# A change to a kernel

A Trainium2 kernel in Tile. Each change is traced through the code before it is run; then its result is given, and at the end why.

## The inputs

From the reference program:

~~~python
D_MODEL = 1024
BATCH = 1
SEQ = 1024
DEPTH = 1
DEC_BATCH = 1
DEC_SEQ = 64
PAST_LEN = 128
CHUNK = 64
PLE_DIM = 256
W_A = D_MODEL
N_BLOCKS_A = 16
BLOCK_A = W_A // N_BLOCKS_A
CONV_W = 4
LRU_C = 8.0
N_HEADS_B = 16
HEAD_DIM = 64
W_B = N_HEADS_B * HEAD_DIM
Q_BLOCK = 128
N_BRANCH = 2
D_IN_TOTAL = 2 * W_A + 4 * W_B + N_HEADS_B + N_BRANCH * D_MODEL
EPS = 1e-6
kernel_name = "hawk_fox_parallel_stream_step"
_drawn_inputs = setup_inputs
def setup_inputs(seed: int = 0) -> dict:
    key = jax.random.key(seed)
    ks = jax.random.split(key, 32)
    f32 = jnp.float32
    nrm = lambda k, shape, s=1.0: (jax.random.normal(k, shape, f32) * s)
    u_a = jax.random.uniform(ks[20], (DEPTH, W_A), f32, minval=0.9, maxval=0.999)
    a0 = u_a ** (1.0 / LRU_C)
    return {
        "x_prompt": nrm(ks[0], (BATCH, SEQ, D_MODEL)),
        "x_sample": nrm(ks[1], (DEC_BATCH, DEC_SEQ, D_MODEL)),
        "p_prompt": nrm(ks[2], (DEPTH, BATCH, SEQ, PLE_DIM)),
        "p_sample": nrm(ks[3], (DEPTH, DEC_BATCH, DEC_SEQ, PLE_DIM)),
        "cache_k": nrm(ks[4], (DEPTH, DEC_BATCH, PAST_LEN, N_HEADS_B, HEAD_DIM)),
        "cache_v": nrm(ks[5], (DEPTH, DEC_BATCH, PAST_LEN, N_HEADS_B, HEAD_DIM)),
        "cache_logf": jax.nn.log_sigmoid(3.0 + nrm(ks[6], (DEPTH, DEC_BATCH, PAST_LEN, N_HEADS_B))),
        "state_h": nrm(ks[7], (DEPTH, DEC_BATCH, W_A), 0.5),
        "state_conv": nrm(ks[8], (DEPTH, DEC_BATCH, CONV_W - 1, W_A)),
        "w_in": nrm(ks[9], (DEPTH, D_MODEL, D_IN_TOTAL), D_MODEL ** -0.5),
        "conv_w": nrm(ks[10], (DEPTH, CONV_W, W_A), 0.5),
        "conv_b": nrm(ks[11], (DEPTH, W_A), 0.01),
        "w_rg_a": nrm(ks[12], (DEPTH, N_BLOCKS_A, BLOCK_A, BLOCK_A), BLOCK_A ** -0.5),
        "b_rg_a": nrm(ks[13], (DEPTH, W_A), 0.01),
        "w_rg_x": nrm(ks[14], (DEPTH, N_BLOCKS_A, BLOCK_A, BLOCK_A), BLOCK_A ** -0.5),
        "b_rg_x": nrm(ks[15], (DEPTH, W_A), 0.01),
        "a_param": jnp.log(a0) - jnp.log1p(-a0),
        "b_f": 3.0 + nrm(ks[16], (DEPTH, N_HEADS_B), 0.5),
        "w_branch": nrm(ks[17], (DEPTH, N_BRANCH, W_A, D_MODEL), W_A ** -0.5),
        "w_o": nrm(ks[18], (DEPTH, D_MODEL, D_MODEL), D_MODEL ** -0.5),
        "g_pre": 1.0 + nrm(ks[19], (DEPTH, D_MODEL), 0.01),
        "g_post": 1.0 + nrm(ks[21], (DEPTH, D_MODEL), 0.01),
        "w_ple_gate": nrm(ks[22], (DEPTH, D_MODEL, D_MODEL), D_MODEL ** -0.5),
        "w_ple_proj": nrm(ks[23], (DEPTH, PLE_DIM, D_MODEL), PLE_DIM ** -0.5),
        "g_ple": 1.0 + nrm(ks[24], (DEPTH, D_MODEL), 0.01),
    }
def setup_inputs(seed=0):
    import zlib
    import numpy as np
    out = dict(_drawn_inputs(seed))
    spreads = {}
    factors = {'cache_logf': 14.419,
     'b_rg_a': 46.096,
     'b_rg_x': 42.548,
     'g_pre': 5.664,
     'g_post': 42.057,
     'g_ple': 64.0,
     'state_conv': 2.946,
     'conv_b': 5.969}
    for name, (base, spread) in spreads.items():
        noise = np.random.default_rng([zlib.crc32(name.encode()), seed]).standard_normal(out[name].shape)
        drawn = base * np.exp(spread * noise) if base else spread * noise
        out[name] = __import__('jax').numpy.asarray(drawn.astype(out[name].dtype))
    for name, factor in factors.items():
        out[name] = (out[name] * factor).astype(out[name].dtype)
    return out
~~~

## The kernel

This version passes the check below. Parts that the changes do not touch are left out, as marked.

~~~python
from collections import deque
import concourse.bass as bass
import concourse.tile as tile
from concourse import mybir
F32 = mybir.dt.float32
F32R = mybir.dt.float32r
AF = mybir.ActivationFunctionType
ALU = mybir.AluOpType
AX = mybir.AxisListType
P = 128
D = 1024
KT = D // P
SEQ = 1024
DEC = 64
T = SEQ + DEC
NBLK = SEQ // P
PAST = 128
NH = 16
HD = 64
NP = NH // 2
PLE = 256
EPS = 1e-6
NEG = -1e30
C_XA, C_GA, C_Q, C_K, C_V, C_GB, C_FL, C_MA, C_MB = (
    0, 1024, 2048, 3072, 4096, 5120, 6144, 6160, 7184)
CH = [(0, 364), (364, 364), (728, 360)]
VCH = [(0, 346), (346, 346), (692, 348)]
W_SC = 1092
GC = 364
LAT_S0, LAT_S1, LAT_T, LAT_V = 2500.0, 3200.0, 2500.0, 1500.0
AHEAD = 4000
WAKE = 32
GA_EARLY = (1, 3, 5)
LN1P = [1.0 / 15, 1.0 / 13, 1.0 / 11, 1.0 / 9, 1.0 / 7, 1.0 / 5, 1.0 / 3]
class Pool:
    def __init__(self, tc, **kw):
        self.guard = tc.tile_pool(**kw)
        self.pool = self.guard.__enter__()
    def tile(self, *a, **kw):
        return self.pool.tile(*a, **kw)
    def close(self):
        self.guard.__exit__(None, None, None)
def hybrid_step(tc, a, o):
    nc = tc.nc
    PSUM = bass.MemoryType.PSUM
    act, dve, pool, pe, sp = nc.scalar, nc.vector, nc.gpsimd, nc.tensor, nc.sync
    def sb(name, bufs=1, side=None):
        kw = {"side": side} if side else {}
        return Pool(tc, name=name, bufs=bufs, reuse_waits="tile", **kw)
    def ps(name, bufs=1):
        return Pool(tc, name=name, bufs=bufs, space=PSUM, reuse_waits="tile")
    def f(ap):
        return ap.bitcast(F32)
    def copy_act(out, in_, scale=1.0):
        act.activation(out=out, in_=in_, func=AF.Copy, scale=scale)
    def sub(eng, out, in0, in1):
        eng.tensor_tensor(out=out, in0=in0, in1=in1, op=ALU.subtract)
    dram = Pool(tc, name="dram", bufs=1, space=bass.MemoryType.DRAM)
    d_rows = dram.tile([NH, 6, SEQ], F32, name="d_rows")
    d_cs = dram.tile([2, NH, PAST + DEC], F32, name="d_cs")
    d_ma = dram.tile([KT, P, T], F32, name="d_ma")
    d_mb = dram.tile([KT, P, T], F32, name="d_mb")
    d_y = dram.tile([NP, P, T], F32, name="d_y")
    d_gb = dram.tile([KT, P, T], F32, name="d_gb")
    d_ga = dram.tile([KT, P, T], F32, name="d_ga")
    d_mix = dram.tile([KT, P, T], F32, name="d_mix")
    cst = sb("cst")
    warm = cst.tile([P, 1], F32, name="warm")
    dve.memset(warm[:, :], 1.0)
    act.activation(out=warm[:, :], in_=warm[:, :], func=AF.Sqrt)
    ident = cst.tile([P, P], F32, name="ident")
# ... lines 72 to 74 left out
    mask = cst.tile([P, P], F32, name="mask")
# ... lines 76 to 78 left out
    mask_s = cst.tile([P, PAST + DEC], F32, name="mask_s")
# ... lines 80 to 84 left out
    head_of = cst.tile([2, P], F32, name="head_of")
# ... lines 86 to 90 left out
    ones = cst.tile([P, PAST + DEC], F32, name="ones")
    pool.memset(ones[:, :], 1.0)
    vt = cst.tile([P, 96], F32, name="vt")
    sp4 = cst.tile([P, KT], F32, name="sp4")
    nsp8 = cst.tile([P, KT], F32, name="nsp8")
    fin = cst.tile([P, 8, KT], F32, name="fin")
    small = sb("small", bufs=2)
    def tiny(n, name, w=1, tag=None):
        return small.tile([P, w], F32, name=name, tag=tag or name)[:n, :]
    def rstd_of(ss, out, scale, tmp=None):
        n = ss.shape[0]
        v, y, t = tmp or [tiny(n, f"r_{c}") for c in "vyt"]
        dve.tensor_scalar(out=v, in0=ss, scalar1=scale, scalar2=EPS, op0=ALU.mult, op1=ALU.add)
        act.activation(out=y, in_=v, func=AF.Sqrt)
        dve.reciprocal(out=y, in_=y)
        dve.tensor_tensor(out=t, in0=y, in1=y, op=ALU.mult)
        dve.tensor_tensor(out=t, in0=t, in1=v, op=ALU.mult)
        dve.tensor_scalar(out=t, in0=t, scalar1=-0.5, scalar2=1.5, op0=ALU.mult, op1=ALU.add)
        dve.tensor_tensor(out=out, in0=y, in1=t, op=ALU.mult)
    def half_log1p_exp_neg_abs(pl, x, w, name):
        e, s, q = (pl.tile([P, w], F32, name=f"{name}_{k}")[:, :] for k in "esq")
# ... lines 112 to 122 left out
    def three(out, ah, al, bh, bl, start, stop):
        pe.matmul(out, ah, bh, start=start, stop=False)
        pe.matmul(out, ah, bl, start=False, stop=False)
        pe.matmul(out, al, bh, start=False, stop=stop)
    def passes(out, pairs):
        for i, ((ah, al), (bh, bl)) in enumerate(pairs):
            three(out, ah, al, bh, bl, i == 0, i == len(pairs) - 1)
    def passes_half(out, pairs):
        n = len(pairs)
        for i, (xhl, (bh, bl)) in enumerate(pairs):
            if i == 0:
                pe.matmul(out, xhl, bh, start=True, stop=False)
            pe.matmul(out[:DEC, :], xhl[:, :DEC], bl, start=False, stop=False)
            if i > 0:
                pe.matmul(out, xhl, bh, start=False, stop=(i == n - 1))
    def panel_steps(pl, wh, wl, xs, evac, chunks=CH):
        for c, (t0, n) in enumerate(chunks):
            acc = pl.tile([P, 512], F32, name="acc", tag="acc")
            for k in range(KT):
                three(acc[:, :n], wh[:, k, :], wl[:, k, :], xs[k][0][:, t0:t0 + n], xs[k][1][:, t0:t0 + n],
                      k == 0, k == KT - 1)
                if k == KT - 1:
                    evac(c, t0, n, acc[:, :n])
                yield
    def run(steps):
        for _ in steps:
            pass
# ... lines 150 to 153 left out
    wpool = sb("wpool", bufs=2)
# ... lines 155 to 167 left out
    def choose():
        if qk_left and may_project[0](qk_left[0]) and len(gates) <= n_gates - 2:
            p = qk_left.popleft()
            ks, qs_ = (w_in[:, c + p * P:c + (p + 1) * P] for c in (C_K, C_Q))
            return [(ks, ("k", p)), (qs_, ("q", p))]
        if gates:
            src, dst = gates.popleft()
            return [(src, ("r", dst))]
        if not qk_left and later:
            return [later.popleft()]
        return []
    def fetch(src, tag):
        raw = wpool.tile([P, KT, P], F32, name="wraw")
        tc.keep_in_program_order(sp.dma_start(raw[:, :, :], src.rearrange("(k p) n -> p k n", p=P)))
        ahead.append([tag, raw, None])
    chosen = deque()
    def look_ahead():
        while len(ahead) < 2:
            if not chosen:
                chosen.extend(choose())
            if not chosen:
                return
            fetch(*chosen.popleft())
    def split_next(eng):
        if ahead and ahead[0][2] is None:
            raw = ahead[0][1]
            wh = wpool.tile([P, KT, P], F32R, name="wh")
            wl = wpool.tile([P, KT, P], F32R, name="wl")
            copy_act(wh[:, :, :], raw[:, :, :])
            sub(eng, wl[:, :, :], raw[:, :, :], f(wh[:, :, :]))
            ahead[0][2] = (wh, wl)
    def panel(eng=None):
        look_ahead()
        if not ahead:
            return None
        split_next(eng or dve)
        tag, _, w = ahead.popleft()
        look_ahead()
        split_next(eng or dve)
        return tag, w
    def spill(dst, t0, n, z):
        s = wpool.tile([P, GC], F32, name="st")
        copy_act(s[:, :n], z)
        act.dma_start(dst[:, t0:t0 + n], s[:, :n])
    mm = ps("mm", bufs=2)
    xpool = sb("xpool")
    XH = [xpool.tile([P, 4, T], F32R, name=f"xh{g}") for g in range(2)]
    XL = [xpool.tile([P, 4, T], F32R, name=f"xl{g}") for g in range(2)]
    xs = [(XH[k // 4][:, k % 4, :], XL[k // 4][:, k % 4, :]) for k in range(KT)]
# ... lines 217 to 220 left out
    fl = flp.tile([P, NBLK + 1, NH], F32, name="fl")
    lp = flp.tile([P, NH], F32, name="lp")
    g_pre = p1.tile([P, D], F32, name="g_pre")
    bf = p1.tile([P, NH], F32, name="bf")
    x_src = [(a["x_prompt"][b * P:(b + 1) * P, :], P, b * P) for b in range(NBLK)]
    x_src.append((a["x_sample"], DEC, SEQ))
    wvh = p1.tile([P, KT, 1040], F32R, name="wvh")
    wvl = p1.tile([P, KT, 1040], F32R, name="wvl")
    wf_raw = p1.tile([P, KT, NH], F32, name="wf_raw")
    xsl = p1.tile([P, KT, P], F32R, name="xsl")
    x_in = []
    x_nm = {}
    def load_x(b):
        src, n, _ = x_src[b]
        t = p1.tile([P, D], F32, name="x_in", tag="x_in", bufs=2)
        sp.dma_start(t[:n, :], src)
        x_in.append(t)
    raws = {}
    def load_wv(k):
        if k in (3, 4):
            raw = wpool.tile([P, KT, P], F32, name="wraw").rearrange("p k n -> p (k n)")
        else:
            raw = p1.tile([P, D], F32, name="wv_raw", tag="wv_raw", bufs=3)
        sp.dma_start(raw[:, :], w_in[k * P:(k + 1) * P, C_V:C_V + D])
        raws[k] = raw
    def split_wv(k):
        raw = raws.pop(k)
        copy_act(wvh[:, k, :D], raw[:, :])
        c = VCH[-1][0] if k else 0
        if k:
            sub(dve, wvl[:, k, :c], raw[:, :c], f(wvh[:, k, :c]))
        sub(pool, wvl[:, k, c:D], raw[:, c:], f(wvh[:, k, c:D]))
    def square_x(b):
        _, n, t0 = x_src[b]
        x = x_in[b]
        xn = p1.tile([P, D], F32, name="xn", tag="xn", bufs=1)
        ss = tiny(n, "ss")
        act.activation(out=xn[:n, :], in_=x[:n, :], func=AF.Square, accum_out=ss)
        x_nm[b] = xn, ss
    def rstd_x(b):
        r = tiny(x_src[b][1], "r_r")
        rstd_of(x_nm[b][1], r, 1.0 / D)
        x_nm[b] = x_nm[b][0], r
    def scale_x(b):
        _, n, _ = x_src[b]
        x = x_in[b]
        xn, r = x_nm[b]
        for c in (slice(0, D // 2), slice(D // 2, D)):
            dve.scalar_tensor_tensor(out=xn[:n, c], in0=x[:n, c], scalar=r, in1=g_pre[:n, c],
                                     op0=ALU.mult, op1=ALU.mult)
        x_nm[b] = xn
    def norm_x(b):
        square_x(b)
        rstd_x(b)
        scale_x(b)
    def turn_x(b):
        _, n, t0 = x_src[b]
        xn = x_nm.pop(b)
        for g in range(2):
            tp = p1t.tile([P, 4, P], F32, name="tp", tag="tp")
# ... lines 281 to 298 left out
    wake = p1t.tile([P, 512], F32, name="wake", tag="tp")
    for _ in range(WAKE):
# ... lines 301 to 320 left out
    vec = p1.tile([96, P], F32, name="vec")
# ... lines 322 to 326 left out
    V_CW, V_CB, V_BA, V_BX, V_AP, V_H0, V_HIST = 0, 32, 40, 48, 56, 64, 72
    pool.memset(fl[:, NBLK, :], 0.0)
    def weights(k, c):
        c0, w = VCH[c]
        return wvh[:, k, c0:c0 + w], wvl[:, k, c0:c0 + w]
    def evac_v(b, c, acc):
        _, n, t0 = x_src[b]
# ... lines 334 to 336 left out
        v_sb = p1.tile([P, VCH[-1][1]], F32, name="v_sb", tag="v_sb", bufs=2)
        copy_act(v_sb[:n, :wv], acc[:n, :wv])
        if b == NBLK:
            lo = p1.tile([DEC, VCH[-1][1]], F32, name="v_lo", tag="v_lo", bufs=1)
# ... lines 341 to 347 left out
    pair = [[p1v.tile([P, 512], F32, name="vacc", tag="vacc") for _ in VCH]]
    pair.append([p1v.tile([P, 512], F32, name="vacc", tag="vacc"),
                 mm.tile([P, 512], F32, name="acc", tag="acc"), mm.tile([P, 512], F32, name="acc", tag="acc")])
    def rows(b, ks):
        for k in ks:
            xh, xl = (t[:, b * P:(b + 1) * P] for t in xs[k])
            for p in range(3):
                for c, (_, w) in enumerate(VCH):
                    wh, wl = weights(k, c)
                    pe.matmul(pair[b][c][:, :w], xl if p == 2 else xh, wl if p == 1 else wh,
                              start=(k == 0 and p == 0), stop=(k == KT - 1 and p == 2))
# ... lines 359 to 374 left out
    for b in range(2, NBLK + 1):
        _, n, t0 = x_src[b]
# ... lines 377 to 380 left out
        for c, (_, w) in enumerate(VCH):
            acc = p1v.tile([P, 512], F32, name="vacc", tag="vacc")
# ... lines 383 to 390 left out
        if b == 2:
            vt_p = p1t.tile([P, 4, P], F32, name="vt_p", tag="tp")
# ... lines 393 to 399 left out
    tri = p1b.tile([P, P], F32, name="tri")
# ... lines 401 to 405 left out
    hl = half_log1p_exp_neg_abs(p1b, fl2, nfl, "ls")
    lf = p1b.tile([P, NBLK + 1, NH], F32, name="lf")
# ... lines 408 to 412 left out
    def gate_panel():
        (_, dst), w = panel()
        run(panel_steps(mm, *w, xs, lambda c, t0, n, z: spill(dst, t0, n, z)))
    gate_panel()
    nb = NBLK * NH
    cum_p = p1t.tile([P, 512], F32, name="cum_p", tag="tp")
    pe.matmul(cum_p[:, :nb], tri[:, :], lf2[:, :nb], start=True, stop=True)
    tot_p = p1v.tile([P, 512], F32, name="tot_p", tag="vacc")
    pe.matmul(tot_p[:, :nb], ones[:, :P], lf2[:, :nb], start=True, stop=True)
    cs_p = p1v.tile([P, 512], F32, name="cs_p", tag="vacc")
    pe.matmul(cs_p[:, :NH], tri[:, :], lp[:, :], start=True, stop=True)
    cs_p2 = p1v.tile([P, 512], F32, name="cs_p2", tag="vacc")
    pe.matmul(cs_p2[:DEC, :NH], ones[:, :DEC], lp[:, :], start=True, stop=False)
    pe.matmul(cs_p2[:DEC, :NH], tri[:DEC, :DEC], lf[:DEC, NBLK, :], start=False, stop=True)
    off = p1b.tile([P, NBLK, NH], F32, name="off")
# ... lines 428 to 430 left out
    cum = p1b.tile([P, NBLK, NH], F32, name="cum")
    cum2 = cum.rearrange("p b h -> p (b h)")
    dve.tensor_tensor(out=cum2, in0=cum_p[:, :nb], in1=off.rearrange("p b h -> p (b h)"), op=ALU.add)
    cs = p1b.tile([P, 2, NH], F32, name="cs")
# ... lines 435 to 437 left out
    for half in range(2):
        ct = p1t.tile([P, 512], F32, name="ct", tag="tp")
        for j in range(4):
            pe.transpose(ct[:NH, j * P:(j + 1) * P], cum[:, half * 4 + j, :], ident[:, :])
        cr = p1b.tile([NH, 6, 512], F32R, name="cr", tag="cr", bufs=2)
# ... lines 443 to 449 left out
    cs_t = p1v.tile([P, 512], F32, name="cs_t", tag="vacc")
    pe.transpose(cs_t[:NH, :PAST], cs[:, 0, :], ident[:, :])
    pe.transpose(cs_t[:NH, PAST:PAST + DEC], cs[:DEC, 1, :], ident[:DEC, :DEC])
    cs_r = p1b.tile([NH, 2, PAST + DEC], F32, name="cs_r")
# ... lines 454 to 458 left out
    neg = p1b.tile([P, KT], F32, name="neg")
# ... lines 460 to 471 left out
    qs = p2.tile([P, P], F32, name="qs")
    pool.memset(qs[:, :], 0.0)
    diag = [tuple(p2.tile([P, 512], F32R, name=f"diag{i}{s}") for s in "hl") for i in range(2)]
# ... lines 475 to 481 left out
    def spent(ns):
        now[0] += ns
    def project_k(p):
        for j in range(2):
            h = 2 * p + j
            t = {n: p2.tile([P, SEQ], F32R, name=n, tag=n, bufs=3) for n in ("q1", "q2", "k1", "k2")}
# ... lines 488 to 490 left out
        k_t[p] = p2.tile([P, T], F32, name="k_t", tag="k_t", bufs=1)
        def evac(c, t0, n, z):
            m = min(n, SEQ - t0)
            copy_act(k_t[p][:, t0:t0 + n], z)
            for j in range(2):
                t, zj = heads[2 * p + j], z[j * HD:(j + 1) * HD, :m]
                copy_act(t["k1"][:HD, t0:t0 + m], zj)
                sub(dve, t["k2"][:HD, t0:t0 + m], zj, f(t["k1"][:HD, t0:t0 + m]))
            if c == len(CH) - 1:
                for j in range(2):
                    t = heads[2 * p + j]
                    sp.dma_start(f(t["k1"][HD:, :]), f(t["k1"][:HD, :]))
        return evac
    def project_q(p):
        def evac(c, t0, n, z):
            m = min(n, SEQ - t0)
            for j in range(2):
                t, zj = heads[2 * p + j], z[j * HD:(j + 1) * HD, :m]
                copy_act(t["q1"][:HD, t0:t0 + m], zj, HD ** -0.5)
                dve.scalar_tensor_tensor(out=t["q1"][HD:, t0:t0 + m], in0=zj, scalar=HD ** -0.5,
                                         in1=f(t["q1"][:HD, t0:t0 + m]), op0=ALU.mult, op1=ALU.subtract)
            if m < n:
                for j in range(2):
                    js = slice(j * HD, (j + 1) * HD)
                    copy_act(qs[js, js], z[js, m:n], HD ** -0.5)
            if c == len(CH) - 1:
                for j in range(2):
                    t = heads[2 * p + j]
                    sp.dma_start(f(t["q2"][:HD, :]), f(t["q1"][:HD, :]))
                qk_at[p] = now[0] + 5000.0
# ... lines 521 to 541 left out
    def load_v(p):
        raw = p2.tile([P, NBLK, P], F32, name="v_raw", tag="v_raw", bufs=1)
        sp.dma_start(raw[:, :, :], o["v_prompt"][:, p * P:(p + 1) * P].rearrange("(b q) d -> q b d", q=P))
        for j in range(2):
            vv = p2.tile([P, NBLK, 2, HD], F32R, name="vv", tag="vv", bufs=3)
            src = raw[:, :, j * HD:(j + 1) * HD]
            pool.tensor_copy(vv[:, :, 0, :], src)
            sub(pool, vv[:, :, 1, :], src, f(vv[:, :, 0, :]))
            heads_v[2 * p + j] = vv
    heads_v = {}
    smp = {}
    def load_sample(p):
        cols = slice(p * P, (p + 1) * P)
        L = PAST + DEC
        t = {n: p2.tile(s, F32, name=n, tag=n, bufs=1) for n, s in
             (("kc", [P, P]), ("vc", [P, P]), ("vn", [DEC, P]), ("ckr", [2, L]), ("cqr", [1, P]))}
        sp.dma_start(t["kc"][:, :], a["cache_k"][:, cols])
        sp.dma_start(t["vc"][:, :], a["cache_v"][:, cols])
        sp.dma_start(t["vn"][:, :], o["v_sample"][:, cols])
        sp.dma_start(t["ckr"][:, :], d_cs[1, 2 * p:2 * p + 2, :])
        sp.dma_start(t["cqr"].rearrange("o (h t) -> o h t", h=2), d_cs[0:1, 2 * p:2 * p + 2, PAST:])
        smp[p] = t
    def scores(h, q2, par, pr):
# ... lines 565 to 569 left out
        s = p2s.tile([P, 1024 if big else 512], F32, name="s2" if big else "s1", tag="s2" if big else "s1")
# ... lines 571 to 596 left out
    def turn(u, g, q2, pr):
        tp = p2t.tile([P, 512], F32, name="tp2", tag="tp2")
# ... lines 599 to 604 left out
        else:
            th = p2.tile([P, 512], F32R, name="th", tag="th", bufs=2)
            tl = p2.tile([P, 512], F32R, name="tl", tag="tl", bufs=2)
# ... lines 608 to 616 left out
    def values(u, g, h, q2):
        vv = heads_v[h]
        if g == 0:
            pvs[u] = p2v.tile([P, 512], F32, name="pv", tag="pv")
# ... lines 621 to 629 left out
        if g == q2:
            lo = p2.tile([HD, 256], F32, name="lo", tag="lo", bufs=1)
            y = p2.tile([HD, 256], F32, name="y", tag="y", bufs=2)
# ... lines 633 to 636 left out
    def keys_out(p, g):
        bs = range(4 * g, min(4 * g + 4, NBLK + 1))
        tp = p2t.tile([P, 512], F32, name="tpk", tag="tp2")
        st = p2.tile([P, 512], F32, name="k_st", tag="k_st", bufs=1)
# ... lines 641 to 652 left out
    LS = PAST + DEC
    def sample_keys(p):
        t = smp[p]
        t["ks"] = p2.tile([P, LS], F32, name="ks", tag="ks", bufs=1)
        tp = p2t.tile([P, 512], F32, name="tps", tag="tp2")
        pe.transpose(tp[:, :P], t["kc"][:, :], ident[:, :])
        spent(109.0)
        copy_act(t["ks"][:, :PAST], tp[:, :P])
        pool.tensor_copy(t["ks"][:, PAST:], k_t[p][:, SEQ:])
    def sample_scores(p):
        t = smp[p]
        s = p2s.tile([P, 512], F32, name="s1", tag="s1")
# ... lines 665 to 672 left out
        pr = t["pr"] = p2.tile([P, LS], F32, name="prs", tag="prs", bufs=1)
# ... lines 674 to 676 left out
    def sample_turn(p):
        t = smp[p]
        pr = t["pr"]
        tp = p2t.tile([P, 512], F32, name="tps2", tag="tp2")
        pe.transpose(tp[:, :P], pr[:, :PAST], ident[:, :])
        pe.transpose(tp[:DEC, P:2 * P], pr[:, PAST:], ident[:, :])
        spent(218.0)
        pt = t["pt"] = p2.tile([P, 2, P], F32, name="pts", tag="pts", bufs=1)
        copy_act(pt[:, 0, :], tp[:, :P])
        copy_act(pt[:DEC, 1, :], tp[:DEC, P:2 * P])
    def sample_values(p):
        t = smp.pop(p)
        pv = p2v.tile([P, 512], F32, name="pvs", tag="pv")
        pe.matmul(pv[:, :P], t["vc"][:, :], t["pt"][:, 0, :], start=True, stop=False)
        pe.matmul(pv[:, :P], t["vn"][:, :], t["pt"][:DEC, 1, :], start=False, stop=True)
        spent(440.0)
        ys = p2.tile([P, DEC], F32, name="ys", tag="ys", bufs=1)
        for j in range(2):
            js = slice(j * HD, (j + 1) * HD)
            dve.tensor_copy(ys[js, :], pv[js, js])
        sp.dma_start(d_y[p][:, SEQ:], ys[:, :])
    units = [(h, q2) for h in range(NH) for q2 in (0, 3, 1, 2)]
    U = len(units)
    UP = 8
# ... lines 701 to 745 left out
    def go(step):
        kind, x, i = step
        if kind == "s":
            h, q2 = units[x]
            big = q2 >= 2
            if i == 0:
                prs[x] = [p2.tile([P, 1024 if big else 512], F32, name="pb" if big else "pm",
# ... lines 753 to 777 left out
        else:
            sample_values(x)
            v_free[0] = now[0] + LAT_V
            if x + 1 < NP:
                load_sample(x + 1)
        if kind in ("t", "ko", "sk", "st"):
            t_free.popleft()
            t_free.append(now[0] + LAT_T)
            due[step] = now[0] + LAT_T
        done.add(step)
    def buffers_free(p):
        return p == 0 or all(x in done for x in (("s", UP * (p - 1) + 3, 1), ("ss", p - 1, 0), ("ko", p - 1, 2)))
    may_project[0] = lambda p: p == 0 or ("s", UP * (p - 1), 0) in done
    load_v(0)
    load_sample(0)
    fill = filler()
    while s_q or t_q or v_q:
        best = None
        for q in (s_q, v_q, t_q):
            if q:
                at = ready(q[0])
                if at is not None and at <= now[0]:
                    best = q
                    break
        if best is not None:
            go(best.popleft())
        elif not next(fill, False):
            at, best = min((r, i) for i, r in ((i, ready(q[0])) for i, q in enumerate((s_q, v_q, t_q)) if q)
                           if r is not None)
            now[0] = max(now[0], at)
    run(fill)
    p2v.close()
    p2t.close()
    p2s.close()
    p2.close()
    mm.close()
    mm = ps("mm8", bufs=8)
    ypool = sb("ypool", side="right")
    ya = [(ypool.tile([P, T], F32R, name=f"yah{k}"), ypool.tile([P, T], F32R, name=f"yal{k}")) for k in range(KT)]
    p3 = sb("p3")
    xps, us, gws = {}, {}, {}
    def cv(v, k):
        return vt[:, v + k:v + k + 1]
    def recur_in(k):
        raw = wpool.tile([P, GC], F32, name="st")[:, :2 * P].rearrange("p (i n) -> p i n", i=2)
        gh = p3.tile([P, 2, P], F32R, name="g_h")
        gl = p3.tile([P, 2, P], F32R, name="g_l")
        pool.memset(raw[:, :, :], 0.0)
        for i, name in enumerate(("w_rg_a", "w_rg_x")):
            for j in range(2):
                js = slice(j * HD, (j + 1) * HD)
                sp.dma_start(raw[js, i, js], a[name][2 * k + j])
        xp = p3.tile([P, W_SC + 3], F32, name="xp")
        pool.memset(xp[:, 0:3], 0.0)
        pool.memset(xp[:, W_SC + 2:W_SC + 3], 0.0)
        hist = vt[:, V_HIST:V_HIST + 24].rearrange("p (j k) -> p j k", k=KT)
        pool.tensor_copy(xp[:, SEQ + 3:SEQ + 6], hist[:, :, k])
        def evac(c, t0, n, z):
            m = min(n, SEQ - t0)
            copy_act(xp[:, t0 + 3:t0 + 3 + m], z[:, :m])
            if m < n:
                copy_act(xp[:, SEQ + 6:SEQ + 6 + DEC], z[:, m:n])
        tag, w = panel()
        assert tag == ("x", k)
        run(panel_steps(mm, *w, xs, evac))
        xps[k] = xp, raw, gh, gl
    def convolve(k):
        xp, raw, gh, gl = xps.pop(k)
        copy_act(gh[:, :, :], raw[:, :, :])
        sub(pool, gl[:, :, :], raw[:, :, :], f(gh[:, :, :]))
        pool.tensor_copy(fin[:, 0:3, k], xp[:, SEQ:SEQ + 3])
        pool.tensor_copy(fin[:, 3:6, k], xp[:, W_SC - 1:W_SC + 2])
        u = p3.tile([P, W_SC], F32, name="u")
        dve.tensor_scalar(out=u[:, :], in0=xp[:, 0:W_SC], scalar1=cv(V_CW, k), scalar2=cv(V_CB, k),
                          op0=ALU.mult, op1=ALU.add)
        for tap in range(1, 4):
            dve.scalar_tensor_tensor(out=u[:, :], in0=xp[:, tap:tap + W_SC], scalar=cv(V_CW + tap * KT, k),
                                     in1=u[:, :], op0=ALU.mult, op1=ALU.add)
        uh = p3.tile([P, W_SC], F32R, name="uh")
        ul = p3.tile([P, W_SC], F32R, name="ul", tag="ul")
        copy_act(uh[:, :], u[:, :])
        sub(dve, ul[:, :], u[:, :], f(uh[:, :]))
        us[k], gws[k] = (u, uh, ul), (gh, gl)
    def recur(k):
        col = slice(k, k + 1)
        (u, uh, ul), (gh, gl) = us.pop(k), gws.pop(k)
        r = p3.tile([P, W_SC], F32, name="r")
        x = p3.tile([P, W_SC], F32, name="x")
        for i, dst, bias in ((1, x, V_BX), (0, r, V_BA)):
            for c in range(3):
                cs_ = slice(c * GC, (c + 1) * GC)
                acc = mm.tile([P, 512], F32, name="gacc", tag="acc")
                three(acc[:, :GC], gh[:, i, :], gl[:, i, :], uh[:, cs_], ul[:, cs_], True, True)
                act.activation(out=dst[:, cs_], in_=acc[:, :GC], func=AF.Sigmoid, bias=cv(bias, k))
        e = p3.tile([P, W_SC], F32, name="e")
        act.activation(out=e[:, :], in_=r[:, :], func=AF.Exp, scale=nsp8[:, col])
        act.activation(out=r[:, :], in_=r[:, :], func=AF.Tanh, scale=sp4[:, col])
        pool.tensor_tensor(out=x[:, :], in0=x[:, :], in1=u[:, :], op=ALU.mult)
        q = p3.tile([P, W_SC], F32, name="q")
        act.activation(out=q[:, :], in_=r[:, :], func=AF.Sqrt)
        dve.scalar_tensor_tensor(out=r[:, :], in0=e[:, :], scalar=1.0, in1=r[:, :], op0=ALU.add, op1=ALU.mult)
        dve.tensor_scalar(out=r[:, :], in0=r[:, :], scalar1=-1.0, scalar2=1.0, op0=ALU.mult, op1=ALU.add)
        dve.scalar_tensor_tensor(out=q[:, :], in0=e[:, :], scalar=1.0, in1=q[:, :], op0=ALU.add, op1=ALU.mult)
        dve.tensor_tensor(out=x[:, :], in0=x[:, :], in1=q[:, :], op=ALU.mult)
        pool.memset(r[:, SEQ:SEQ + 3], 0.0)
        pool.tensor_copy(x[:, SEQ + 2:SEQ + 3], cv(V_H0, k))
        dve.tensor_tensor_scan(out=e[:, :], data0=r[:, :], data1=x[:, :], initial=0.0, op0=ALU.mult, op1=ALU.add)
        pool.tensor_copy(fin[:, 6, col], e[:, SEQ - 1:SEQ])
        pool.tensor_copy(fin[:, 7, col], e[:, W_SC - 2:W_SC - 1])
        states[k] = e
    states, silus = {}, {}
    def own_gate(k):
        sg = silus[k] = p3.tile([P, T], F32, name="sg")
        def evac(c, t0, n, z):
            c_ = slice(t0, t0 + n)
            act.activation(out=sg[:, c_], in_=z, func=AF.Sigmoid)
            dve.tensor_tensor(out=sg[:, c_], in0=z, in1=sg[:, c_], op=ALU.mult)
        if k in GA_EARLY:
            sp.dma_start(sg[:, :], d_ga[k])
            for t0, n in CH:
                s = wpool.tile([P, GC], F32, name="st")
                act.activation(out=s[:, :n], in_=sg[:, t0:t0 + n], func=AF.Sigmoid)
                dve.tensor_tensor(out=sg[:, t0:t0 + n], in0=s[:, :n], in1=sg[:, t0:t0 + n], op=ALU.mult)
            return
        tag, w = panel()
        assert tag == ("g", k)
        run(panel_steps(mm, *w, xs, evac))
    def recur_out(k):
        e, sg = states.pop(k), silus.pop(k)
        dve.tensor_tensor(out=sg[:, :SEQ], in0=e[:, :SEQ], in1=sg[:, :SEQ], op=ALU.mult)
        dve.tensor_tensor(out=sg[:, SEQ:], in0=e[:, SEQ + 3:SEQ + 3 + DEC], in1=sg[:, SEQ:], op=ALU.mult)
        copy_act(ya[k][0][:, :], sg[:, :])
        sub(dve, ya[k][1][:, :], sg[:, :], f(ya[k][0][:, :]))
    class Held:
        def __init__(self, want, xs):
            got, self.w = panel()
            assert got == want
            self.xs = xs
            self.accs = [mm.tile([P, 512], F32, name="held", tag="acc") for _ in CH]
        def part(self, ks, evac=None):
            for c, (t0, n) in enumerate(CH):
                for k in ks:
                    three(self.accs[c][:, :n], self.w[0][:, k, :], self.w[1][:, k, :],
                          self.xs[k][0][:, t0:t0 + n], self.xs[k][1][:, t0:t0 + n], k == 0, k == KT - 1)
                if evac:
                    evac(c, t0, n, self.accs[c][:, :n])
    recur_in(0)
    convolve(0)
    for k in range(KT - 1):
        recur_in(k + 1)
        with tc.high_priority(AHEAD):
            convolve(k + 1)
        with tc.high_priority(AHEAD):
            recur(k)
        own_gate(k)
        recur_out(k)
    k = KT - 1
    own_gate(k)
    with tc.high_priority(AHEAD):
        recur(k)
    recur_out(k)
    first = [Held(("a", 0), ya)]
    first[0].part(range(k))
    first.append(Held(("a", 1), ya))
    first[1].part(range(k))
    p3.close()
    xpool.close()
    ybpool = sb("ybpool")
    yb = [tuple(ybpool.tile([P, T], F32R, name=f"yb{i}{k}") for i in "hl") for k in range(KT)]
    p4 = sb("p4", bufs=2)
    def branch_b(k):
        t = p4.tile([P, T], F32, name="yb_in")
        z = p4.tile([P, T], F32, name="gb_in")
        s = p4.tile([P, T], F32, name="gb_s", bufs=1)
        sp.dma_start(t[:, :], d_y[k])
        sp.dma_start(z[:, :], d_gb[k])
        act.activation(out=s[:, :], in_=z[:, :], func=AF.Sigmoid)
        pool.tensor_tensor(out=t[:, :], in0=t[:, :], in1=z[:, :], op=ALU.mult)
        dve.tensor_tensor(out=t[:, :], in0=t[:, :], in1=s[:, :], op=ALU.mult)
        h, l = yb[k]
        copy_act(h[:, :], t[:, :])
        sub(dve, l[:, :], t[:, :], f(h[:, :]))
    def gate_in(pl, src):
        g = pl.tile([P, T], F32, name="gate", tag="gate", bufs=2)
        sp.dma_start(g[:, :], src)
        act.activation(out=g[:, :], in_=g[:, :], func=AF.Sigmoid)
        return g
    g_next = gate_in(p4, d_ma[0])
    for of in range(KT):
# ... lines 967 to 969 left out
        def evac_a(c, t0, n, z):
            s = wpool.tile([P, GC], F32, name="st")
            dve.tensor_tensor(out=s[:, :n], in0=z, in1=g[:, t0:t0 + n], op=ALU.mult)
            sp.dma_start(d_mix[of][:, t0:t0 + n], s[:, :n])
        if of < 2:
            first[of].part([KT - 1], evac_a)
        else:
            tag, w = panel()
            assert tag == ("a", of)
            run(panel_steps(mm, *w, ya, evac_a))
        branch_b(of)
        if of == 2:
            ft_p = mm.tile([P, 512], F32, name="ft_p", tag="acc")
            pe.transpose(ft_p[:64, :P], fin.rearrange("p s k -> p (s k)"), ident[:, :])
            ft = p4.tile([64, P], F32, name="ft", bufs=1)
            dve.tensor_copy(ft[:, :], ft_p[:64, :P])
            at = 0
            for name, n in (("conv_prompt", 24), ("conv_sample", 24), ("h_prompt", 8), ("h_sample", 8)):
                sp.dma_start(o[name], ft[at:at + n, :])
                at += n
    p4.close()
    ypool.close()
    NQ = 4
    QW = D // NQ
    wq0 = sb("wq0", side="right")
    mxpool = sb("mxpool", side="right")
    p5 = sb("p5")
    mix = [tuple(mxpool.tile([P, T], F32R, name=f"mx{i}{of}") for i in "hl") for of in range(KT)]
    def mix_in(of):
        g = gate_in(p5, d_mb[of])
        m = p5.tile([P, T], F32, name="ma_in", tag="ma_in", bufs=2)
        sp.dma_start(m[:, :], d_mix[of])
        return g, m
    def quarter(pl, raws, src, q):
        wh = pl.tile([P, KT, QW], F32R, name="wqh", tag="wqh")
        wl = pl.tile([P, KT, QW], F32R, name="wql", tag="wql")
        for i in range(2):
            ks_ = slice(4 * i, 4 * i + 4)
            raw = raws.tile([P, KT, P], F32, name="wraw", tag="wraw", bufs=2).rearrange("p (k a) n -> p k (a n)", a=2)
            sp.dma_start(raw, src[4 * i * P:(4 * i + 4) * P, q * QW:(q + 1) * QW].rearrange("(k p) n -> p k n", p=P))
            copy_act(wh[:, ks_, :], raw)
            sub(dve, wl[:, ks_, :], raw, f(wh[:, ks_, :]))
        return wh, wl
    m_next = mix_in(0)
    wo = []
    for of in range(KT):
# ... lines 1016 to 1018 left out
        def evac_b(c, t0, n, z):
            s = wpool.tile([P, GC], F32, name="st")
            c_ = slice(t0, t0 + n)
            dve.tensor_tensor(out=s[:, :n], in0=z, in1=g[:, c_], op=ALU.mult)
            dve.tensor_tensor(out=s[:, :n], in0=s[:, :n], in1=ma_[:, c_], op=ALU.add)
            copy_act(mix[of][0][:, c_], s[:, :n])
            sub(dve, mix[of][1][:, c_], s[:, :n], f(mix[of][0][:, c_]))
        tag, w = panel()
        assert tag == ("b", of)
# ... lines 1028 to 1038 left out
    hs = [hpool.tile([P, D], F32, name=f"h{b}") for b in range(NBLK + 1)]
    ssq = hpool.tile([P, NBLK + 1, NQ], F32, name="ssq")
    pool.memset(ssq[DEC:, NBLK, :], 1.0)
    rs6 = hpool.tile([P, 4, NBLK + 1], F32, name="rs6")
    g_post = hpool.tile([P, D], F32, name="g_post")
    sp.dma_start(g_post[:, :], a["g_post"].partition_broadcast(P))
    wo.append(quarter(wq, p6, a["w_o"], 1))
    mxs = p6.tile([P, KT, P], F32R, name="mxs")
# ... lines 1047 to 1051 left out
    def load_pin(b):
        _, n, t0 = x_src[b]
        pin = pins[b] = tpool.tile([P, PLE], F32, name="pe_in", tag="pe_in", bufs=2)
        sp.dma_start(pin[:n, :], a["p_prompt"][t0:t0 + n, :] if b < NBLK else a["p_sample"])
    def turn_h(b, pl, psum):
        n = x_src[b][1]
        pin = pins.pop(b)
        th = pl.tile([P, 10, P], F32R, name="hth", tag="hth")
        tl = pl.tile([P, 10, P], F32R, name="htl", tag="htl")
        for g in range(3):
            ks_ = range(4 * g, min(4 * g + 4, 10))
            tp = psum.tile([P, 4, P], F32, name="tp7", tag="acc")
# ... lines 1064 to 1073 left out
    def rstd_post(b0, b1):
        v, y, t, r = (rs6[:, i, b0:b1] for i in range(4))
        dve.tensor_reduce(out=r, in_=ssq[:, b0:b1, :], axis=AX.X, op=ALU.add)
        rstd_of(r, r, 1.0 / D, (v, y, t))
    x_res = {}
    def load_res(b, pl):
        src, n, _ = x_src[b]
        x = x_res[b] = pl.tile([P, D], F32, name="x6", tag="x6")
        sp.dma_start(x[:n, :], src)
    def post_norm(b):
        n = x_src[b][1]
        hb, x = hs[b][:n, :], x_res.pop(b)
        dve.scalar_tensor_tensor(out=hb, in0=hb, scalar=rs6[:n, 3, b:b + 1], in1=g_post[:n, :],
                                 op0=ALU.mult, op1=ALU.mult)
        dve.tensor_tensor(out=hb, in0=hb, in1=x[:n, :], op=ALU.add)
# ... lines 1089 to 1092 left out
    for q in range(NQ):
# ... lines 1094 to 1102 left out
        for b in range(NBLK + 1):
            _, n, t0 = x_src[b]
            acc = mm.tile([P, 512], F32, name="acc6", tag="acc")
# ... lines 1106 to 1110 left out
            else:
                passes_half(acc[:, :QW], [(mxs[:, k, :], pairs[k]) for k in range(KT)])
                lo = p6.tile([DEC, QW], F32, name="lo6")
                copy_act(lo[:, :], acc[DEC:, :QW])
                dve.tensor_tensor(out=hs[b][:n, qc], in0=acc[:n, :QW], in1=lo[:, :], op=ALU.add)
            jk = p6.tile([P, QW], F32, name="junk", tag="junk", bufs=1)
# ... lines 1117 to 1131 left out
    pr_raw = p7.tile([P, 2, D], F32, name="pr_raw", bufs=1)
    wph = p7.tile([P, 2, D], F32R, name="wph", bufs=1)
    wpl = p7.tile([P, 2, D], F32R, name="wpl", bufs=1)
# ... lines 1135 to 1138 left out
    g_ple = p7.tile([P, D], F32, name="g_ple", bufs=1)
    sp.dma_start(g_ple[:, :], a["g_ple"].partition_broadcast(P))
    load_res(B7[3], p7)
    def product(b, acc, k0, pairs):
        th, tl = ops[b]
        _, n, _ = x_src[b]
        if n == P:
            passes(acc, [((th[:, k0 + k, :], tl[:, k0 + k, :]), w) for k, w in enumerate(pairs)])
            return acc
        passes_half(acc, [(th[:, k0 + k, :], w) for k, w in enumerate(pairs)])
        lo = p7.tile([DEC, QW], F32, name="lo7")
        copy_act(lo[:, :], acc[DEC:, :])
        dve.tensor_tensor(out=lo[:, :], in0=acc[:n, :], in1=lo[:, :], op=ALU.add)
        return lo
    def gate_q(b, ple, q):
        n = x_src[b][1]
        acc = mm.tile([P, 512], F32, name="acc7", tag="acc")
        z = product(b, acc[:, :QW], 0, [(wg[q][0][:, k, :], wg[q][1][:, k, :]) for k in range(KT)])
        act.activation(out=ple[:n, q * QW:(q + 1) * QW], in_=z[:n, :], func=AF.Sigmoid)
    def proj_q(b, ple, q):
        n = x_src[b][1]
        qc = slice(q * QW, (q + 1) * QW)
        acc = mm.tile([P, 512], F32, name="acc7p", tag="acc")
        z = product(b, acc[:, :QW], KT, [(wph[:, k, qc], wpl[:, k, qc]) for k in range(2)])
        return lambda: dve.tensor_tensor(out=ple[:n, qc], in0=z[:n, :], in1=ple[:n, qc], op=ALU.mult)
    def y_out(b):
        _, n, t0 = x_src[b]
        return o["y_prompt"][t0:t0 + n, :] if b < NBLK else o["y_sample"]
    def finish(b, ple):
        n = x_src[b][1]
        pb = ple[:n, :]
        for q in range(NQ):
            proj_q(b, ple, q)()
        jk = p7.tile([P, D], F32, name="junk7", bufs=1)
        ss, r = tiny(n, "ss"), tiny(n, "r_r")
        act.activation(out=jk[:n, :], in_=pb, func=AF.Square, accum_out=ss)
        rstd_of(ss, r, 1.0 / D)
        dve.scalar_tensor_tensor(out=pb, in0=pb, scalar=r, in1=g_ple[:n, :], op0=ALU.mult, op1=ALU.mult)
        dve.tensor_tensor(out=pb, in0=pb, in1=hs[b][:n, :], op=ALU.add)
        sp.dma_start(y_out(b), pb)
    ples = [None] * len(B7)
    for i7, b in enumerate(B7[:-1]):
        ples[i7] = p7.tile([P, D], F32, name="ple")
# ... lines 1182 to 1195 left out
    ple = p7.tile([P, D], F32, name="ple")
    pg = p7.tile([P, D], F32, name="junk7", bufs=1)
    ss4 = p7.tile([P, NQ], F32, name="ss4")
    times = [proj_q(b, ple, q) for q in range(NQ)]
    for q in range(NQ):
# ... lines 1201 to 1204 left out
        sq = p7.tile([P, QW], F32, name="lo7s", bufs=1)
# ... lines 1206 to 1225 left out
_VIEWS = {
# ... lines 1227 to 1233 left out
_OUTS = [
# ... lines 1235 to 1242 left out
def kernel(**inputs):
# ... lines 1244 to 1247 left out
    arrays, ins, outs = {}, {}, {}
    for name, shape in _VIEWS.items():
        x = _np.ascontiguousarray(inputs[name]).reshape(shape)
        arrays[f"in_{name}"] = x
        ins[name] = nc.dram_tensor(f"in_{name}", shape, mybir.dt.from_np(x.dtype), kind="ExternalInput").ap()
    for name, shape, _ in _OUTS:
        outs[name] = nc.dram_tensor(f"out_{name}", shape, F32, kind="ExternalOutput").ap()
# ... lines 1255 to 1259 left out
~~~

## The check

Each version is built for the chip and then run in the instruction-level simulator with its race detector on. The run must end, and the outputs must be finite and agree with the reference within bounds. A version can fail by a data race, a semaphore race, a deadlock, NaN or inf, wrong values, a read of memory that it has not written, or a refusal by the build. The simulator fills memory that was never written with NaN and refuses most reads of bytes that still belong to an earlier tile. Tile gives a tile its slot at its first write; tiles of one tag take their slots in the order in which the code first writes them, while other ready work may be reordered; a deadlock over slots is found when the kernel is built.

## Change 1, to the kernel above

~~~diff
--- before.py
+++ after.py
@@ -813,11 +813,21 @@
     mm.close()
     mm = ps("mm8", bufs=8)
     ypool = sb("ypool", side="right")
-    ya = [(ypool.tile([P, T], F32R, name=f"yah{k}"), ypool.tile([P, T], F32R, name=f"yal{k}")) for k in range(KT)]
+    def room_y(pl, k):
+        return tuple(pl.tile([P, T if k < 5 or (k, i) == (5, "h") else W_SC], F32R, name=f"ya{i}{k}") for i in "hl")
+    ya = [room_y(ypool, k) for k in range(5)]
+    early = sb("early", side="right")
+    lent = {n: early.tile([P, T if n == "sg" else W_SC], F32, name=f"{n}_e") for n in ("sg", "q", "u", "e", "x", "r")}
     p3 = sb("p3")
-    xps, us, gws = {}, {}, {}
+    xps, us, gws, sig, eq, silus, outs = {}, {}, {}, {}, {}, {}, {}
     def cv(v, k):
         return vt[:, v + k:v + k + 1]
+    lent_k = (1, 3, 5)
+    held = []
+    def room(name, k):
+        t = lent[name] if k in lent_k else p3.tile([P, T if name == "sg" else W_SC], F32, name=name)
+        held.append(t)
+        return t[:, :]
     def recur_in(k):
         raw = wpool.tile([P, GC], F32, name="st")[:, :2 * P].rearrange("p (i n) -> p i n", i=2)
         gh = p3.tile([P, 2, P], F32R, name="g_h")
@@ -839,75 +849,92 @@
                 copy_act(xp[:, SEQ + 6:SEQ + 6 + DEC], z[:, m:n])
         tag, w = panel()
         assert tag == ("x", k)
-        run(panel_steps(mm, *w, xs, evac))
         xps[k] = xp, raw, gh, gl
+        return panel_steps(mm, *w, xs, evac)
+    def chunk(steps):
+        for _ in range(KT):
+            next(steps)
     def convolve(k):
         xp, raw, gh, gl = xps.pop(k)
         copy_act(gh[:, :, :], raw[:, :, :])
         sub(pool, gl[:, :, :], raw[:, :, :], f(gh[:, :, :]))
         pool.tensor_copy(fin[:, 0:3, k], xp[:, SEQ:SEQ + 3])
         pool.tensor_copy(fin[:, 3:6, k], xp[:, W_SC - 1:W_SC + 2])
-        u = p3.tile([P, W_SC], F32, name="u")
-        dve.tensor_scalar(out=u[:, :], in0=xp[:, 0:W_SC], scalar1=cv(V_CW, k), scalar2=cv(V_CB, k),
+        u = room("u", k)
+        dve.tensor_scalar(out=u, in0=xp[:, 0:W_SC], scalar1=cv(V_CW, k), scalar2=cv(V_CB, k),
                           op0=ALU.mult, op1=ALU.add)
         for tap in range(1, 4):
-            dve.scalar_tensor_tensor(out=u[:, :], in0=xp[:, tap:tap + W_SC], scalar=cv(V_CW + tap * KT, k),
-                                     in1=u[:, :], op0=ALU.mult, op1=ALU.add)
+            dve.scalar_tensor_tensor(out=u, in0=xp[:, tap:tap + W_SC], scalar=cv(V_CW + tap * KT, k),
+                                     in1=u, op0=ALU.mult, op1=ALU.add)
+        us[k], gws[k] = u, (gh, gl)
+    def split_u(k):
+        u = us[k]
         uh = p3.tile([P, W_SC], F32R, name="uh")
         ul = p3.tile([P, W_SC], F32R, name="ul", tag="ul")
-        copy_act(uh[:, :], u[:, :])
-        sub(dve, ul[:, :], u[:, :], f(uh[:, :]))
-        us[k], gws[k] = (u, uh, ul), (gh, gl)
-    def recur(k):
-        col = slice(k, k + 1)
+        copy_act(uh[:, :], u)
+        sub(dve, ul[:, :], u, f(uh[:, :]))
+        us[k] = u, uh, ul
+    def gate(k):
         (u, uh, ul), (gh, gl) = us.pop(k), gws.pop(k)
-        r = p3.tile([P, W_SC], F32, name="r")
-        x = p3.tile([P, W_SC], F32, name="x")
+        x, r = room("x", k), room("r", k)
         for i, dst, bias in ((1, x, V_BX), (0, r, V_BA)):
             for c in range(3):
                 cs_ = slice(c * GC, (c + 1) * GC)
                 acc = mm.tile([P, 512], F32, name="gacc", tag="acc")
                 three(acc[:, :GC], gh[:, i, :], gl[:, i, :], uh[:, cs_], ul[:, cs_], True, True)
                 act.activation(out=dst[:, cs_], in_=acc[:, :GC], func=AF.Sigmoid, bias=cv(bias, k))
-        e = p3.tile([P, W_SC], F32, name="e")
-        act.activation(out=e[:, :], in_=r[:, :], func=AF.Exp, scale=nsp8[:, col])
-        act.activation(out=r[:, :], in_=r[:, :], func=AF.Tanh, scale=sp4[:, col])
-        pool.tensor_tensor(out=x[:, :], in0=x[:, :], in1=u[:, :], op=ALU.mult)
-        q = p3.tile([P, W_SC], F32, name="q")
-        act.activation(out=q[:, :], in_=r[:, :], func=AF.Sqrt)
-        dve.scalar_tensor_tensor(out=r[:, :], in0=e[:, :], scalar=1.0, in1=r[:, :], op0=ALU.add, op1=ALU.mult)
-        dve.tensor_scalar(out=r[:, :], in0=r[:, :], scalar1=-1.0, scalar2=1.0, op0=ALU.mult, op1=ALU.add)
-        dve.scalar_tensor_tensor(out=q[:, :], in0=e[:, :], scalar=1.0, in1=q[:, :], op0=ALU.add, op1=ALU.mult)
-        dve.tensor_tensor(out=x[:, :], in0=x[:, :], in1=q[:, :], op=ALU.mult)
+        pool.tensor_tensor(out=x, in0=x, in1=u, op=ALU.mult)
+        sig[k] = x, r
+    def decay(k):
+        x, r = sig[k]
+        col = slice(k, k + 1)
+        e = room("e", k)
+        act.activation(out=e, in_=r, func=AF.Exp, scale=nsp8[:, col])
+        act.activation(out=r, in_=r, func=AF.Tanh, scale=sp4[:, col])
+        eq[k] = e
+    def root(k):
+        q = room("q", k)
+        act.activation(out=q, in_=sig[k][1], func=AF.Sqrt)
+        eq[k] = eq[k], q
+    def state(k):
+        col = slice(k, k + 1)
+        (x, r), (e, q) = sig.pop(k), eq.pop(k)
+        dve.scalar_tensor_tensor(out=r, in0=e, scalar=1.0, in1=r, op0=ALU.add, op1=ALU.mult)
+        dve.tensor_scalar(out=r, in0=r, scalar1=-1.0, scalar2=1.0, op0=ALU.mult, op1=ALU.add)
+        dve.scalar_tensor_tensor(out=q, in0=e, scalar=1.0, in1=q, op0=ALU.add, op1=ALU.mult)
+        dve.tensor_tensor(out=x, in0=x, in1=q, op=ALU.mult)
         pool.memset(r[:, SEQ:SEQ + 3], 0.0)
         pool.tensor_copy(x[:, SEQ + 2:SEQ + 3], cv(V_H0, k))
-        dve.tensor_tensor_scan(out=e[:, :], data0=r[:, :], data1=x[:, :], initial=0.0, op0=ALU.mult, op1=ALU.add)
+        dve.tensor_tensor_scan(out=e, data0=r, data1=x, initial=0.0, op0=ALU.mult, op1=ALU.add)
         pool.tensor_copy(fin[:, 6, col], e[:, SEQ - 1:SEQ])
         pool.tensor_copy(fin[:, 7, col], e[:, W_SC - 2:W_SC - 1])
-        states[k] = e
-    states, silus = {}, {}
+        sg = silus.pop(k)
+        y = outs[k] = sg if k not in lent_k else r if k < 5 else p3.tile([P, W_SC + 3], F32, name="xp")[:, :W_SC]
+        eng = dve if k == KT - 1 else pool
+        eng.tensor_tensor(out=y[:, :SEQ], in0=e[:, :SEQ], in1=sg[:, :SEQ], op=ALU.mult)
+        eng.tensor_tensor(out=y[:, SEQ:T], in0=e[:, SEQ + 3:SEQ + 3 + DEC], in1=sg[:, SEQ:T], op=ALU.mult)
+    def split_y(k):
+        y = outs.pop(k)[:, :T]
+        copy_act(ya[k][0][:, :T], y)
+        sub(dve, ya[k][1][:, :T], y, f(ya[k][0][:, :T]))
     def own_gate(k):
-        sg = silus[k] = p3.tile([P, T], F32, name="sg")
+        sg = silus[k] = room("sg", k)
         def evac(c, t0, n, z):
             c_ = slice(t0, t0 + n)
             act.activation(out=sg[:, c_], in_=z, func=AF.Sigmoid)
             dve.tensor_tensor(out=sg[:, c_], in0=z, in1=sg[:, c_], op=ALU.mult)
         if k in GA_EARLY:
-            sp.dma_start(sg[:, :], d_ga[k])
-            for t0, n in CH:
-                s = wpool.tile([P, GC], F32, name="st")
-                act.activation(out=s[:, :n], in_=sg[:, t0:t0 + n], func=AF.Sigmoid)
-                dve.tensor_tensor(out=sg[:, t0:t0 + n], in0=s[:, :n], in1=sg[:, t0:t0 + n], op=ALU.mult)
-            return
+            sp.dma_start(sg[:, :T], d_ga[k])
+            return None
         tag, w = panel()
         assert tag == ("g", k)
-        run(panel_steps(mm, *w, xs, evac))
-    def recur_out(k):
-        e, sg = states.pop(k), silus.pop(k)
-        dve.tensor_tensor(out=sg[:, :SEQ], in0=e[:, :SEQ], in1=sg[:, :SEQ], op=ALU.mult)
-        dve.tensor_tensor(out=sg[:, SEQ:], in0=e[:, SEQ + 3:SEQ + 3 + DEC], in1=sg[:, SEQ:], op=ALU.mult)
-        copy_act(ya[k][0][:, :], sg[:, :])
-        sub(dve, ya[k][1][:, :], sg[:, :], f(ya[k][0][:, :]))
+        return panel_steps(mm, *w, xs, evac)
+    def early_gate(k):
+        sg = silus[k]
+        for t0, n in CH:
+            s = wpool.tile([P, GC], F32, name="st")
+            act.activation(out=s[:, :n], in_=sg[:, t0:t0 + n], func=AF.Sigmoid)
+            dve.tensor_tensor(out=sg[:, t0:t0 + n], in0=s[:, :n], in1=sg[:, t0:t0 + n], op=ALU.mult)
     class Held:
         def __init__(self, want, xs):
             got, self.w = panel()
@@ -921,22 +948,72 @@
                           self.xs[k][0][:, t0:t0 + n], self.xs[k][1][:, t0:t0 + n], k == 0, k == KT - 1)
                 if evac:
                     evac(c, t0, n, self.accs[c][:, :n])
-    recur_in(0)
+    seq = tc.manual_schedule(engines={act.engine, dve.engine})
+    seq.__enter__()
+    run(recur_in(0))
+    xa = recur_in(1)
     convolve(0)
-    for k in range(KT - 1):
-        recur_in(k + 1)
-        with tc.high_priority(AHEAD):
-            convolve(k + 1)
-        with tc.high_priority(AHEAD):
-            recur(k)
-        own_gate(k)
-        recur_out(k)
+    split_u(0)
+    run(xa)
+    for k in range(0, KT - 2, 2):
+        gate(k)
+        convolve(k + 1)
+        if k:
+            split_y(k - 2)
+        ga = own_gate(k)
+        chunk(ga)
+        split_u(k + 1)
+        chunk(ga)
+        if k:
+            state(k - 1)
+        run(ga)
+        own_gate(k + 1)
+        xa = recur_in(k + 2)
+        chunk(xa)
+        chunk(xa)
+        if k:
+            split_y(k - 1)
+        run(xa)
+        gate(k + 1)
+        convolve(k + 2)
+        early_gate(k + 1)
+        xa = recur_in(k + 3)
+        decay(k)
+        chunk(xa)
+        split_u(k + 2)
+        decay(k + 1)
+        chunk(xa)
+        root(k)
+        root(k + 1)
+        state(k)
+        run(xa)
     k = KT - 1
-    own_gate(k)
-    with tc.high_priority(AHEAD):
-        recur(k)
-    recur_out(k)
+    gate(k - 1)
+    convolve(k)
+    decay(k - 1)
+    root(k - 1)
+    split_y(k - 3)
+    ga = own_gate(k - 1)
+    chunk(ga)
+    split_u(k)
+    state(k - 1)
+    run(ga)
+    gate(k)
+    state(k - 2)
+    early.close()
+    late = sb("late", side="right")
+    ya += [room_y(late, i) for i in range(5, KT)]
+    split_y(k - 1)
+    ga = own_gate(k)
+    decay(k)
+    root(k)
+    chunk(ga)
+    split_y(k - 2)
+    run(ga)
     first = [Held(("a", 0), ya)]
+    state(k)
+    split_y(k)
+    seq.__exit__(None, None, None)
     first[0].part(range(k))
     first.append(Held(("a", 1), ya))
     first[1].part(range(k))
@@ -988,6 +1065,7 @@
                 sp.dma_start(o[name], ft[at:at + n, :])
                 at += n
     p4.close()
+    late.close()
     ypool.close()
     NQ = 4
     QW = D // NQ
~~~

### Trace

1. The diff in order.
 - `ypool` keeps `ya[0..4]`. A new right-side pool `early` holds six `lent` tiles (sg of T=1088, and q, u, e, x, r of W_SC=1092) for k in (1, 3, 5). `room` picks a lent tile or a p3 tile.
 - `recur_in` returns its generator instead of running it. `chunk` advances a generator by 8 steps.
 - `recur` is split into `gate`, `decay`, `root` and `state`. `split_u` leaves `convolve`, and `recur_out` becomes the end of `state` plus `split_y`.
 - `own_gate` returns its generator, and `early_gate` takes the sigmoid for k = 1, 3, 5.
 - The loop is rewritten under `tc.manual_schedule` for the scalar and vector engines. `early` closes, and `late` supplies `ya[5..7]`.
 - `late.close()` is added before `ypool.close()`.

2. Does `late` fit where `early` was? Early takes one T tile and five W_SC tiles. `room_y` for 5, 6, 7 gives T for (5, "h") and W_SC for the other five. The sizes match in the same sequence, so 5h lies on sg, 5l on q, 6h on u, 6l on e, 7h on x and 7l on r. The right-side nesting is ypool, then early or late, and the closes follow that nesting.

3. Does the space hold? Padding each tile to 32 bytes per partition:
 - p3: 2·1024 + 4384 + 7·4384 + 4352 = 41472
 - xpool: 4·17408 = 69632
 - wpool: 2·(3·4096 + 1472) = 27520
 - ypool with early: 10·4352 + 4352 + 5·4384 = 69792
 - cst, printed tiles: 3808

 The sum is 212224, plus `small`, some of whose tags lie in lines left out. The Trainium skill gives about 208 KiB usable, about 212,800, which leaves about 600 for `small`. Its five printed tags at two buffers take 320. Growth over the old kernel is 160 bytes. The total cannot be closed because hidden tags may exist; no printed line exceeds the limit.

4. Does the panel order still match the asserts? The old order is x0, x1, g0, x2, x3, g2, x4, x5, g4, x6, x7, g6, g7, a0. The new calls give x0, x1, then per k = 0, 2, 4: g(k), x(k+2), x(k+3); then g6, g7, a0. It is the same list. Each `panel()` call splits the next weights into the slot of the previous panel, and every previous generator has been exhausted by `run` at that point. The asserts and the two wh/wl slots hold.

5. Can the single-buffer p3 tags deadlock when scalar and vector keep program order?
 - xp: `xa = recur_in(1)` emits `pool.memset(xp[:, 0:3], 0.0)` before `convolve(0)` reads xp(0). That memset waits for xp(0) to be released. GpSimd is not among the manual engines, so its part of `convolve(0)` may go first. The scalar writes of xp(1) come in `run(xa)`, after `convolve(0)`. No cycle.
 - uh and ul: `split_u(1)` follows `gate(0)`, `split_u(2)` follows `gate(1)`, `split_u(7)` follows `gate(6)`.
 - gh and gl: `convolve(k+1)` always follows `gate(k)`.
 - x, r, e, q in p3: `gate(2)` follows `state(0)`, `gate(6)` follows `state(4)`, and `gate(7)` and `decay(7)` follow `state(6)`.
 - st: raw2 is read in `convolve(2)` before the three `s` tiles of `early_gate(1)`.

 Each earlier tile's scalar and vector accesses stand before the next tile's, so no cycle appears.

6. Are the lent tiles reused too soon? For k=1 and k=3: `state(1)` in trip k=2 comes before `own_gate(3)`, so sg is free. `y` is `r`, and `split_y(1)` comes before `gate(3)` rewrites r. In trip k=4 the same holds for 3 and 5. For k=5, `y` is a p3 tile named xp, first written after `convolve(7)` has read xp(7), and `state(5)` stands before `early.close()`. Nothing lent is named afterwards.

7. Who writes sg before `state` reads it? `state` ends with
 `eng.tensor_tensor(out=y[:, :SEQ], in0=e[:, :SEQ], in1=sg[:, :SEQ], op=ALU.mult)`
 and a second line reading `sg[:, SEQ:T]`. So all 1088 columns must have been written earlier in the program.
 - First trip, k=0: `ga = own_gate(0)`; `chunk`, `chunk`, `run(ga)` give columns 0–363, 364–727 and 728–1087. `state(0)` comes at the end of the trip, so it reads complete data.
 - Middle trip, k=2: `state(1)` stands between chunks of g2, but it reads lent sg(1), loaded by DMA and finished by `early_gate(1)` in trip 0. This closes. `state(2)` comes after its own `run(ga)`.
 - Trip k=4: `state(3)` likewise reads the lent tile, and `state(4)` comes after `run(ga)`.
 - k=7: `run(ga)` precedes `state(k)`, so this closes.

8. The tail for k−1 = 6 remains:
 `ga = own_gate(k - 1)`, `chunk(ga)`, `split_u(k)`, `state(k - 1)`, `run(ga)`.
 Is g6 complete when `state(6)` is emitted? 6 is neither in `GA_EARLY` nor in `lent_k`, so sg(6) is a p3 tile filled only by `evac`. `chunk` runs `for _ in range(KT): next(steps)`, eight steps. `panel_steps` yields once per k, so eight steps are exactly c=0, `CH[0]` = (0, 364). When `state(6)` reads `sg[:, :1024]`, only columns 0–363 have been written. Columns 364–1023, and 1024–1087 in the second multiply, get their first `evac` write in the later `run(ga)`.

9. Could another line fill them first? `split_y(4)` only reads the earlier sg(4), and `split_u(7)` writes uh and ul. Dependencies follow program order: the later `evac` writes become writes after `state`'s read and write, so scheduling cannot place them before it. The slot last belonged to sg(4), so columns 364 onward of the new tile hold that earlier tile's bytes. `state(6)` itself writes y in place, and `run(ga)` would then overwrite columns 364–1087 with a bare gate, so values would be wrong as well.

10. Remaining places. `split_y` covers 0–7 once each. The late tiles are written on `:T`, and `Held.part` and `panel_steps` read no column past 1087. Moving the output multiply to GpSimd is legal: its operands e, sg and y are in SBUF.

11. Weighing. The space total and the behaviour of `manual_schedule` are unproven, but no printed line breaks them. Step 8 is certain on every schedule: the multiply in `state(6)` reads sg columns that its tile has not yet had written. Wrong values would follow only if that read were let through. The forecast is a refused read of unwritten bytes still holding an earlier tile's data.

Verdict before the run: it reads memory that it has not written, or goes out of bounds (chance of passing: 4 in 100).

### Result

The version read memory that it had not written, or went out of bounds.

~~~text
RuntimeError: Attempt to read data for sbuf tensor sg_11757 (id: 1652) accessed memory that's potentially conflicting with
  - sg_11336 (line 40, 
~~~

## Trying a fix

Step 8 found it: likely `sg_11757`, the reader's tensor, is sg(6), and `sg_11336` sg(4), its slot's earlier owner (step 9); the message is cut after "line 40". `state(6)` must follow all three g6 chunks, and here it is kept ahead of `gate(7)`, whose x and r take the slots of x(6) and r(6).

~~~diff
--- before.py
+++ after.py
@@ -997,6 +997,6 @@
     chunk(ga)
     split_u(k)
+    run(ga)
     state(k - 1)
-    run(ga)
     gate(k)
     state(k - 2)
~~~

After `run(ga)` the `evac` writes cover 364 + 364 + 360 = 1088 columns of sg(6), all that `state(6)` reads. Its in-place product is no longer overwritten. The evacuations need nothing from `state(6)`, and `gate(7)` and `split_y(6)` still come later, so slot order stays free of a cycle. No tile is added and the space total is unchanged. The remaining risk is a value error or race that the refused read hid. Chance of passing: 91 in 100.

The patched version passed the check.

The result confirms the moved line. The patched version was not run on a chip. It cures the fault, with more order than needed: the cause says `state(6)` "must follow all three g6 chunks", but only its closing multiplies by sg must. On the vector engine the updates of r, q and x and the scan now also stand behind the last two chunks' `evac` multiplies, an overlap given up. A `state(6)` behind `gate(7)` was not tested.

## Why change 1 failed

A reader of a tile has to stand, in the code, after the writes of all the columns it takes. Before the change `own_gate(k)` ran its whole panel ahead of `recur_out(k)`, which protected the multiply. A chip would be harmed too, by the code's order: the multiply would use sg(4)'s bytes, and `run(ga)` would then put the bare gate over columns 364 to 1087 before `split_y(6)`.

The trace in hindsight. The forecast was right, and step 8 decided it. Step 9 named the earlier owner, sg(4), which agrees with two `sg` tiles in the message.

Step 3 left the space total open because of hidden `small` tags; the run got as far as a simulator read, so the build's space check was met. Step 5's finding of no deadlock is borne out by the build, and the `manual_schedule` that step 11 called unproven built too. The patched version passed with the same pools under it. Step 9's wrong values, had the read been allowed, are not run.

To carry over. When a panel is cut into generator chunks with other work placed between them, count which columns each `chunk` has emitted and check them against every column that the interleaved reader takes, in the tail as well as in the loop.
